# A change to a kernel

A Trainium2 kernel in raw Bass. Each change is traced through the code before it is run; then its result is given, and at the end why.

## The inputs

From the reference program:

~~~python
D_MODEL = 2048
BATCH = 1
SEQ = 256
DEPTH = 2
CHUNK = 64
N_A_LAYERS = DEPTH // 2
N_B_LAYERS = DEPTH - N_A_LAYERS
MEM_LEN = 256
MEM_HEADS = 4
MEM_WIDTH = D_MODEL // 4
MEM_HEAD_DIM = MEM_WIDTH // MEM_HEADS
MAIN_WIDTH = D_MODEL - MEM_WIDTH
SSM_HEAD_DIM = 64
SSM_HEADS = MAIN_WIDTH // SSM_HEAD_DIM
SSM_GROUPS = 4
SSM_STATE = 128
CONV_WIDTH = 4
SSM_CONV_DIM = MAIN_WIDTH + 2 * SSM_GROUPS * SSM_STATE
IN_A_WIDTH = MAIN_WIDTH + SSM_CONV_DIM + SSM_HEADS + MEM_WIDTH
DT_MIN = 1e-3
DT_MAX = 1e-1
ATTN_HEAD_DIM = 64
ATTN_HEADS = MAIN_WIDTH // ATTN_HEAD_DIM
KV_HEADS = 4
WINDOW = 128
WINDOW_CHUNKS = WINDOW // CHUNK
ROPE_THETA = 10000.0
IN_B_WIDTH = MAIN_WIDTH + MEM_WIDTH
KV_WIDTH = 2 * KV_HEADS * ATTN_HEAD_DIM
PEER_HEADS = 8
PEER_KEYS = 128
PEER_EXPERTS = PEER_KEYS * PEER_KEYS
PEER_QUERY_DIM = 128
PEER_TOPK = 16
PEER_BLOCK = 128
DEEPNORM_ALPHA = (2.0 * DEPTH) ** 0.25
DEEPNORM_BETA = (8.0 * DEPTH) ** -0.25
LN_EPS = 1e-5
RMS_EPS = 1e-5
~~~

The reference program's inputs, by name, type and shape:

~~~text
x: float32 [1, 256, 2048]
mem: float32 [1, 256, 2048]
positions: int32 [1, 256]
w_in_a: float32 [1, 2048, 4632]
conv_w: float32 [1, 4, 2560]
conv_b: float32 [1, 2560]
dt_bias: float32 [1, 24]
a_log: float32 [1, 24]
d_skip: float32 [1, 24]
ssm_norm_g: float32 [1, 1536]
w_kv_shared: float32 [2048, 512]
w_in_b: float32 [1, 2048, 2048]
attn_sinks: float32 [1, 24]
w_mem_kv: float32 [2, 2048, 1024]
w_out: float32 [2, 2048, 2048]
ln_g: float32 [2, 2, 2048]
ln_b: float32 [2, 2, 2048]
peer_wq: float32 [2, 2048, 1024]
peer_subkeys: float32 [2, 8, 2, 128, 64]
peer_u: float32 [2, 16384, 2048]
peer_v: float32 [2, 16384, 2048]
~~~

## The kernel

This version passes the check below. Parts that the changes do not touch are left out, as marked.

~~~python
import itertools
import concourse.bass as bass
from concourse import mybir
F32 = mybir.dt.float32
F32R = mybir.dt.float32r
U32 = mybir.dt.uint32
I32 = mybir.dt.int32
BF16 = mybir.dt.bfloat16
ALU = mybir.AluOpType
ACT = mybir.ActivationFunctionType
AX = mybir.AxisListType
P = 128
TOK = 256
NT = TOK // P
D = 2048
KC = D // P
PC = D // 2
RING = 4
RAW_SLABS = 3
ARENA = 30720
QX = 4
CQ = KC // QX
# ... lines 23 to 28 left out
CONV_W = 4
# ... lines 30 to 32 left out
PEER_H = 8
KEYS = 128
TOPK = 16
UNITS = NT * PEER_H
PITCH = TOK + 4
LPAD = CONV_W - 1
# ... lines 39 to 42 left out
S_MEM, S_INA, S_OUT, S_WQ, S_EXP, S_INB = 16, 36, KC, PEER_H, KEYS, 20
P_MEM = 0
P_INA = P_MEM + 2 * S_MEM
# ... lines 46 to 49 left out
P_INB = P_V0 + 2 * S_EXP
# ... lines 51 to 55 left out
T_MEM = 0
T_INA = T_MEM + S_MEM
T_WQ0 = T_INA + S_INA
T_U0 = T_WQ0 + S_WQ
T_INB = T_U0 + S_EXP
T_WQ1 = T_INB + S_INB
# ... lines 62 to 75 left out
NS = 64
# ... lines 77 to 99 left out
assert WQ_LOWS + "".join(map("".join, UNIT_FILL)).count("L") == 2 * S_WQ - RING + 2 * (HEAD_TRIPS - 1) * BODY
assert "".join(map("".join, UNIT_FILL)).count("D") + len(DOT_PIECE) * (SPREAD_END - SPREAD0) == PAIRS
# ... lines 102 to 107 stand in the diff
LATE_AT, EARLY_AT = 1, 1 + LATE
SLAB_TRIG, SLAB_VTR, SLAB_SIN, SLAB_ROPE, SLAB_KDUP = 2, 4, 4, 5, 7
SLAB_GROUP = 8
A_MEM, A_Z = XBC_C, XBC_C + MEM_HEADS
A_PLAIN = 12
YSQ_HEAD, SPLIT_HEAD = (9, 15, 21), (11, 17, 23)
A_EXP, A_ADT, A_CS, A_CB, A_XST, A_GROUP, A_SILU = 4, 9, 12, 22, 24, 27, 30
ROPES = 2 + MC
# ... lines 116 to 121 stand in the diff
            return p0 // 2 + (p - p0) % 2, (p - p0) // 2
    return p // 2, p % 2
def split_by(n):
    return 2 * n + 2 + (2 * n in PAIRED_FIRST + PAIRED_LAST)
# ... lines 126 to 129 left out
def ropes_at(k):
    return (0, 1) if k == SLAB_ROPE else (k - 1 - Q_SWA + 2,) if Q_SWA < k <= S_INB else ()
# ... lines 132 to 151 left out
def build(nc, dram):
# ... lines 153 to 205 left out
    psc = nc.psum_tensor("ps", [P, 8, 512], F32)
    ctxs.append(psc)
    ps = psc.__enter__()
    proj = A(0, S_INA, PITCH)
# ... lines 210 to 213 left out
    in_raw = A(24464, KC, TOK)
# ... lines 215 to 233 left out
    proj1 = A(9360, S_INB, TOK)
# ... lines 235 to 242 left out
    kvt_all = A(0, S_MEM, TOK)
# ... lines 244 to 274 left out
    hi_ready, lo_ready, piece_used = sem("hi_ready"), sem("lo_ready"), sem("piece_used")
    evac_done, cross_out, fold_done = sem("evac_done"), sem("cross_out"), sem("fold_done")
# ... lines 277 to 281 left out
    conv_done, silu_done = sem("conv_done"), sem("silu_done")
# ... lines 283 to 298 left out
    ident_ready = sem("ident_ready")
# ... lines 300 to 332 left out
    def with_sink(s, u):
        r, late = u // 2, u % 2
# ... lines 335 to 341 left out
    def _(sp):
        def slab(src, p):
# ... lines 344 to 367 left out
        for dst, name in ((iota, "iota"), (par[:, C_CONVW:C_COLS], "cols")):
            sp.dma_start(dst, dram[name]).then_inc(consts_in, 16)
# ... lines 370 to 379 left out
        sp.dma_start(spill[:, 0:1024], kvt_all[:, 8:12, :]).then_inc(spill_done, 16)
# ... lines 381 to 383 left out
        def experts(layer, u0, v0):
            row0 = layer * S_EXP
            def store(k):
                sp.wait_ge(evac_done, k + ((T_U0, T_U1)[layer] + 1))
# ... lines 388 to 412 left out
        sp.wait_ge(x_ready, QX * 4)
# ... lines 414 to 421 left out
        for q in range(QX):
            sp.wait_ge(xta_ready, 3 * 8 + 2 * (q + 1))
            sp.wait_ge(xtd_ready, 3 * 8 + 2 * (q + 1))
            sp.dma_start(dram["out"][:, q * CQ:(q + 1) * CQ, :], xt[:, q * CQ:(q + 1) * CQ, :]).then_inc(out_done, 16)
        sp.wait_ge(out_done, 16 * QX)
    @block.scalar
    def _(act):
        own = Chain(act, act_own)
        def hi(p, j):
            if p >= RING:
                act.wait_ge(piece_used, p - (RING - 1))
            n, _ = half_of(p)
            act.wait_ge(raw_full[n % RAW_SLABS], 16 * (n // RAW_SLABS + 1))
            if p == 1:
                act.wait_ge(half_in, 16)
# ... lines 437 to 460 stand in the diff
            act.wait_ge(piece_used, split_by(p0 // 2) if k == 0 else k * 2 + (p0 + 2))
            nc.scalar.activation(cross[:, 0:n], ps[:, bank, n:2 * n], ACT.Copy).then_inc(cross_out, 1)
        def copy_out(dst):
            def evac(k, bank):
                nc.scalar.activation(dst(k), ps[:, bank, 0:TOK], ACT.Copy).then_inc(evac_done, 1)
            return evac
        def n_stage(p0, n, source, done=0, source_ready=None):
# ... lines 468 to 484 stand in the diff
                                 ACT.Copy).then_inc(xh_ready, 1)
# ... lines 486 to 497 left out
        def pt_copy(layer, k):
# ... lines 499 to 503 left out
            nc.scalar.activation(pt[:, g % 2, :, 0:n], ps[:, 4:6, 0:n], ACT.Copy).then_inc(pt_evac, 1)
        def o_copy(layer, k, bank):
# ... lines 506 to 511 left out
            else:
                nc.scalar.activation(cat[:, MC + 2 * c:MC + 2 * c + 2, :],
                                     ps[:, bank, :].rearrange("p (a b) -> p a b", a=2),
                                     ACT.Copy, scale=1.0 / ALPHA).then_inc(o_evac, 1)
        def norm(n, p_end, p_next):
            if n < 3:
                hi(p_next, 0)
            for q in range(QX) if n % 2 else ():
                act.wait_ge(bank_ready, NORM_BANKS * n + 2 * q + 1)
                nc.scalar.activation(y_tile[NS:P, q * 512:(q + 1) * 512], ps[0:NS, q, :], ACT.Copy).then_inc(up_moved, 1)
# ... lines 522 to 531 left out
            def turned(q):
                act.wait_ge(xtr_ready, 8 * n + 2 * q + 1)
                for c in (4 * q, 4 * q + 1):
                    gain, shift = C_LN + 2 * n * KC + c, C_LN + (2 * n + 1) * KC + c
                    nc.scalar.activation(xt[:, c, :], ps[:, q, (c % 2) * TOK:(c % 2 + 1) * TOK], ACT.Identity,
                                         bias=par[:, shift:shift + 1], scale=par[:, gain:gain + 1])\
                        .then_inc(xta_ready, 1)
            def high(q):
                act.wait_ge(xta_ready, 8 * n + 2 * (q + 1))
                act.wait_ge(xtd_ready, 8 * n + 2 * (q + 1))
                nc.scalar.activation(xh[:, q * CQ:(q + 1) * CQ, :], xt[:, q * CQ:(q + 1) * CQ, :],
                                     ACT.Copy).then_inc(xh_ready, 1)
            for q in range(3):
                centred(q)
            turned(0)
            if n < 3:
# ... lines 548 to 557 stand in the diff
            turned(3)
            if n < 3:
                high(3)
        def scores_out(layer, h):
            act.wait_ge(sc_ready, PEER_H * layer + h + 1)
            b = 2 + 2 * (h % 3)
            nc.scalar.activation(sc.rearrange("p (t h) w k -> p t h w k", t=NT)[:, :, h],
                                 ps[:, b:b + 2, 0:TOK].rearrange("p w (t k) -> p t w k", t=NT),
                                 ACT.Copy).then_inc(sc_evac, 1)
        def queries(layer, p0, t0):
# ... lines 568 to 570 left out
            t_stage(p0, t0, S_WQ, copy_out(lambda k: qt[:, k, :]), done=RING, between=between, through=True)
# ... lines 572 to 578 stand in the diff
                    if stores:
                        act.wait_ge(h_stored[j], 16 * stores)
                nc.scalar.activation(h_kept[:, k, :] if kept else hring[:, j, :], ps[:, j, 0:ND],
                                     ACT.Gelu).then_inc(evac_done, 1)
            def gates_out(q):
                act.wait_ge(g_ready, q + (layer * QUADS + 1))
                nc.scalar.activation(gate_of[:, :, 4 * q:4 * q + 4],
                                     ps[:, 2 + q % 4, :].rearrange("p (t i) -> p i t", t=4)[:, KEPT:, :],
                                     ACT.Copy).then_inc(g_evac, 1)
# ... lines 588 to 597 left out
            def trip(i, slabs, first=False, spread=False, spread_first=False, exp_at=None, final=False):
                for s in range(slabs):
# ... lines 600 to 603 left out
                    ahead = [] if final and s == slabs - 1 else [2 * s + 2, 2 * s + 3]
# ... lines 605 to 621 left out
            for b in range(4):
                act.wait_ge(xr_ready, 4 * layer + b + 1)
                nc.scalar.activation(xrep[:, b * 512:(b + 1) * 512], ps[:, 2 + b, :], ACT.Copy).then_inc(xr_evac, 1)
# ... lines 625 to 627 left out
            for w in range(2):
                act.wait_ge(selt_ready, layer * 3 + w + 1)
                nc.scalar.activation(sel_t[:, w, :], ps[:, 2 + w, NS:TOK], ACT.Copy).then_inc(selt_evac, 1)
            act.wait_ge(selt_ready, layer * 3 + 3)
            nc.scalar.activation(gate_t, ps[:, 6, NS:TOK], ACT.Copy).then_inc(selt_evac, 1)
# ... lines 633 to 635 left out
            take_side(u0, S_EXP - 1, 1, ND)
            gelu(S_EXP - 1, S_EXP - 1)
            gates_out(QUADS - 1)
# ... lines 639 to 645 stand in the diff
                    if kept:
                        source = h_kept[:, i * 2 + s, :]
                    else:
                        act.wait_ge(act_ready, i * 2 + (layer * (S_EXP - KEPT) - KEPT + s + 1))
# ... lines 650 to 657 stand in the diff
            nc.scalar.activation(hid[:, :], hid[:, :], ACT.Gelu).then_inc(hidg_ready, 1)
# ... lines 659 to 662 left out
            nc.scalar.activation(low_t[0:NS, :], vacc[NS:P, :], ACT.Copy).then_inc(low_moved, 1)
# ... lines 664 to 666 left out
        hi(P_MEM, 0)
        high_quarter(0, 1)
        high_quarter(0, 2)
        hi(P_MEM + 1, 1)
        high_quarter(0, 3)
        hi(P_MEM + 2, 2)
        hi(P_MEM + 3, 3)
        def next_input(half):
            act.wait_ge(piece_used, P_MEM + 2 * S_MEM - 1 + half)
            for q in (2 * half, 2 * half + 1):
                high_quarter(1, q)
        act.wait_ge(l0_in, 32)
# ... lines 679 to 691 stand in the diff
        def beside_ina(k):
# ... lines 693 to 698 left out
            if k == A_ADT + 1:
                act.wait_ge(adt_ready, 1)
                nc.scalar.activation(adt_r[:, 0, :], dts[:, 6, :], ACT.Copy).then_inc(adth_ready, 1)
            if k == XBC_C:
                act.wait_ge(conv_done, 1)
                nc.scalar.activation(xc[:, MC:XBC_C, :], xc[:, MC:XBC_C, :], ACT.Silu).then_inc(silu_done, 1)
            if k == XBC_C + 1:
                nc.scalar.activation(xc[:, 0:MC, :], xc[:, 0:MC, :], ACT.Silu).then_inc(silu_done, 1)
            if k == A_CB:
                for g in range(GROUPS):
                    act.wait_ge(cb_ready, g + 1)
                    nc.scalar.activation(cbm[:, g, P:2 * P], ps[:, 2 + g, P:2 * P], ACT.Copy).then_inc(cbo_ready, 1)
# ... lines 711 to 720 left out
            if k == A_SILU - 1:
# ... lines 722 to 731 stand in the diff
            if g >= 2:
# ... lines 733 to 752 left out
        first_high = lambda k: nc.scalar.activation(act_h[:, k, :], cat[:, k, :], ACT.Copy).then_inc(acth_ready, 1)
# ... lines 754 to 771 left out
        def beside_inb(k):
# ... lines 773 to 775 left out
            if k == SLAB_VTR + 1:
                act.wait_ge(vtr1_ready, 1)
                nc.scalar.activation(vn1_mid[0:64, :], ps[0:64, 7, 0:TOK], ACT.Copy).then_inc(vn1_ready, 1)
                nc.scalar.activation(vn1[:, :, :], ps[:, 6, :].rearrange("p (a b) -> p a b", a=2), ACT.Copy)\
                    .then_inc(vn1_ready, 1)
            if k == SLAB_KDUP:
                for a in range(KV_HEADS // 2):
                    act.wait_ge(kdup_ready, 2 * a + 2)
                    nc.scalar.activation(kdup[:, 2 * a:2 * a + 2, :],
                                         ps[:, 4 + a, :].rearrange("p (a b) -> p a b", a=2),
                                         ACT.Copy).then_inc(kdup_evac, 1)
# ... lines 787 to 789 left out
            if 1 <= g < S_INB - SLAB_GROUP:
# ... lines 791 to 797 stand in the diff
        hi(P_OUT1 + 1, 1)
# ... lines 799 to 802 left out
        hi(P_OUT1 + 2, 2)
# ... lines 804 to 809 left out
        hi(P_OUT1 + 3, 3)
        n_stage(P_OUT1, S_OUT, lambda i, s: cat[:, i * 2 + s, :], done=1, source_ready=(o_evac, 16))
        norm(2, P_WQ1, P_WQ1)
        queries(1, P_WQ1, T_WQ1)
        experts(1, P_U1, P_V1, T_U1)
        norm(3, P_END, None)
    @block.tensor
# ... lines 817 to 827 stand in the diff
            side = ps[:, par_, n:2 * n]
            both = ps[:, par_, 0:2 * n].rearrange("p (a b) -> p a b", a=2)
            for e in range(2):
                j = (2 * s4 + e) % RING
                pe.wait_ge(lo_ready, piece + (e + 1))
                for k in range(KC // 2):
                    kc = e * (KC // 2) + k
                    if x_from is not None and kc % CQ == 0:
                        pe.wait_ge(x_ready, x_from + kc // CQ + 1)
                    w_hi, w_lo = (w[:, j, k * P:(k + 1) * P] for w in (wh, wl))
# ... lines 838 to 845 stand in the diff
            for q in range(3):
                turn(n, q)
            pe.wait_ge(evac_done, t0)
            for q in range(QX):
                for s in range(2):
                    j = q // 2 * 2 + s
                    pe.wait_ge(lo_ready, p0 + j + 1)
                    if s == 0:
                        pe.wait_ge(x_ready, x_from + q + 1)
# ... lines 855 to 857 left out
                    side = ps[:, s, TOK:]
# ... lines 859 to 883 stand in the diff
                if e and then is not None:
                    then()
                j = 2 * s + e
                pe.wait_ge(lo_ready, piece + (e + 1))
# ... lines 888 to 897 left out
                last.then_inc(piece_used, 1)
        def last_slabs_n(piece, chunk):
            def products(s, e, t, q):
# ... lines 901 to 903 left out
                first = mm(out, a_h, w_hi, False, False, skip_group_check=True)
# ... lines 905 to 908 left out
            pe.wait_ge(lo_ready, piece + 1)
            for t, q in banks:
                _, last = products(0, 0, t, q)
            last.then_inc(piece_used, 1)
            pe.wait_ge(actl_ready, chunk + 2)
            pe.wait_ge(lo_ready, piece + 2)
# ... lines 915 to 917 left out
            pe.wait_ge(lo_ready, piece + 4)
            for t, q in banks:
                final = (t, q) == banks[-1]
                first, used = products(0, 1, t, q)
                if (t, q) == banks[0]:
                    first.then_inc(piece_used, 1)
                _, last = products(1, 1, t, q)
                if final:
                    used.then_inc(piece_used, 1)
                last.then_inc(piece_used if final else bank_ready, 1)
# ... lines 928 to 934 left out
        def n_stage(k, p0, c0, n, then=None):
# ... lines 936 to 942 left out
        def slab_v(piece, chunk, dup, s):
# ... lines 944 to 946 left out
            for e in range(2):
                j = 2 * s + e
                pe.wait_ge(lo_ready, piece + (e + 1))
# ... lines 950 to 958 left out
        def last_slabs_v(piece, chunk, dup):
# ... lines 960 to 964 left out
            def whole(s, e, q):
                out, a_h, a_l = ps[:, 4 + 2 * e + q, :], ffn_h[:, s, NS:ND], ffn_l[:, s, NS:ND]
                w_hi, w_lo = (w[:, 2 * e + s, q * 512:(q + 1) * 512] for w in (wh, wl))
                first = mm(out, a_h, w_hi, False, False, skip_group_check=True)
# ... lines 969 to 985 left out
            for q in range(2):
                first = split(0, 1, q)
# ... lines 988 to 1066 left out
        def scores(layer, h, t0):
            if h == 0:
                pe.wait_ge(subk_in, 32 * (layer + 1))
            pe.wait_ge(evac_done, t0 + h + 1)
# ... lines 1071 to 1078 left out
        def queries(layer, p0, t0, x_count):
            first_pair(2 * layer, p0, t0, QX * (x_count - 1))
            for k in range(2, S_WQ):
# ... lines 1082 to 1088 stand in the diff
                if layer or q >= 4:
                    pe.wait_ge(g_evac, q + (layer * QUADS - 3))
# ... lines 1091 to 1095 left out
            def trip(i, slabs, first=False, spreads=False):
                for s in range(slabs):
                    then = None
                    if first and s == 0:
                        def then(e):
                            if e:
                                scores(layer, PEER_H - 1, t0 - S_WQ)
                    if spreads:
                        def then(e, s=s):
# ... lines 1105 to 1111 stand in the diff
            pe.wait_ge(sc_evac, PEER_H * (layer + 1))
            for b in range(4):
                for c in range(4):
                    for r in range(2):
                        last = mm(ps[r * NS:(r + 1) * NS, 2 + b, c * P:(c + 1) * P], xt[:, 4 * b + c, 0:NS], ident,
# ... lines 1117 to 1136 left out
            pe.wait_ge(gs_ready, layer + 1)
            inject(7)
# ... lines 1139 to 1145 stand in the diff
                inject(2 + q % 4)
# ... lines 1147 to 1153 stand in the diff
                pe.wait_ge(x_ready, QX + c // CQ + 1)
# ... lines 1155 to 1163 stand in the diff
                last = nc.tensor.transpose(ps[:, 2 + n, h * P:(h + 1) * P],
                                           kvt_all[:, 8 * (n // 2) + 4 + h, (n % 2) * P:(n % 2 + 1) * P], ident)
            last.then_inc(vtr_ready, 1)
        def turn_dt(e):
# ... lines 1168 to 1179 left out
        def beside_ina(k, e):
# ... lines 1181 to 1184 left out
            if k == A_CB and e:
                pe.wait_ge(silu_done, 1)
# ... lines 1187 to 1190 left out
            if k == A_XST and e:
                pe.wait_ge(silu_done, 2)
# ... lines 1193 to 1201 left out
            if k == A_GROUP and not e:
                pe.wait_ge(xdt_ready, 6)
                pe.wait_ge(evac_done, T_INA + A_MEM + 2)
                mem_scores(0, 0, 2)
            if k == A_GROUP + 1 and not e:
                pe.wait_ge(negm_ready, 1)
                pe.wait_ge(evac_done, T_INA + A_MEM + 4)
# ... lines 1209 to 1212 left out
            if k == A_GROUP + 2:
                if e:
# ... lines 1215 to 1226 stand in the diff
        def rows(h):
            if h >= 2:
# ... lines 1229 to 1254 left out
        for c in range(MC):
# ... lines 1256 to 1259 left out
            if c == 0:
                pe.wait_ge(evac_done, T_INA + S_INA)
# ... lines 1262 to 1287 left out
        n_stage(0, P_OUT0, 0, S_OUT, then=inject_rest)
        queries(0, P_WQ0, T_WQ0, 3)
        experts(0, P_U0, P_V0, T_U0)
        def beside_inb(k):
            if k == SLAB_VTR:
                pe.wait_ge(evac_done, T_INB + 4)
# ... lines 1294 to 1300 left out
            for n in ropes_at(k):
# ... lines 1302 to 1306 left out
                pe.wait_ge(evac_done, T_INB + c + 1)
                mm(ps[:, rot_bank(n), 0:TOK], rcon[:, 0:P], proj1[:, c, :], True, True).then_inc(rot_ready, 1)
# ... lines 1309 to 1314 left out
        def group_scores(g, bank):
            if g >= 1:
                pe.wait_ge(negm_ready, n0 + g)
            if g < 2:
                pe.wait_ge(evac_done, T_INB + Q_MEM + 2 * g + 2)
# ... lines 1320 to 1324 left out
        for k in range(2, S_INB):
            g = k - SLAB_GROUP
            def then(e, k=k, g=g):
# ... lines 1328 to 1334 left out
                if e == 1:
                    if g >= 1:
                        outs(1, g - 1, 6, n0 + g - 1)
# ... lines 1338 to 1344 stand in the diff
        outs(1, g - 1, 6, n0 + g - 1)
        pe.wait_ge(rope_done, g + 2)
# ... lines 1347 to 1370 left out
    def _(pool):
# ... lines 1372 to 1377 left out
        for layer in range(2):
            base = 2 * PAIRS * layer
            pool.wait_ge(evac_done, (T_U0, T_U1)[layer])
            nc.gpsimd.memset(xx[:, :, :, 0:NS].bitcast(F32), 0.0).then_inc(xz_ready, 1)
# ... lines 1382 to 1385 left out
            for j in range(PAIRS):
                gather(v_rows, base + PAIRS + j, j)
                if j == SLOTS - 1:
                    pool.wait_ge(slot_free, base + PAIRS)
                    nc.gpsimd.memset(vacc[NS:P, :], 0.0).then_inc(vacc_ready, 1)
                    pool.wait_ge(vacc_ready, layer + 1)
    @block.vector
    def _(dve):
        own = Chain(dve, dve_own, dve_settled)
        v = nc.vector
# ... lines 1396 to 1407 stand in the diff
            v.tensor_tensor(xl[:, part, :], src[:, part, :], xh[:, part, :].bitcast(F32), ALU.subtract)\
                .then_inc(x_ready, 1)
        def act_low(src, chunk, low_of, high_of):
            dve.wait_ge(acth_ready, chunk + 1)
            v.tensor_tensor(low_of, src, high_of.bitcast(F32), ALU.subtract).then_inc(actl_ready, 1)
        def split_n(p0, c0, n, source, done=0):
# ... lines 1414 to 1424 stand in the diff
            s = g % 3
            if k >= 3:
# ... lines 1427 to 1444 left out
        def normalise(layer, k):
# ... lines 1446 to 1451 left out
            if ATT[layer][k][0]:
                of, flat = den.rearrange("p (a b) -> p a b", a=2), both_heads(s)
                late, early = flat[:, :, LATE_AT:EARLY_AT], flat[:, :, EARLY_AT:EARLY_SINK]
                v.tensor_tensor(late, late, of[:, :, 1:2].broadcast_to([P, 2, LATE]), ALU.mult).then_inc(pn_ready, 1)
# ... lines 1456 to 1467 left out
        def norm(n, p_end, p_next):
            if n < 3:
                lo(p_next, 0)
            def summed(k):
                if k == NORM_BANKS:
                    dve.wait_ge(piece_used, p_end)
# ... lines 1474 to 1502 left out
            def turned(q):
                dve.wait_ge(xtr_ready, 8 * n + 2 * q + 2)
                for c in (4 * q + 2, 4 * q + 3):
                    gain, shift = C_LN + 2 * n * KC + c, C_LN + (2 * n + 1) * KC + c
                    v.tensor_scalar(xt[:, c, :], ps[:, 4 + q, (c % 2) * TOK:(c % 2 + 1) * TOK], par[:, gain:gain + 1],
                                    par[:, shift:shift + 1], ALU.mult, ALU.add).then_inc(xtd_ready, 1)
            for q in range(3):
                centred(q)
            turned(0)
            centred(3)
            if n < 3:
                low_quarter(xt, n + 2, 0)
# ... lines 1515 to 1529 stand in the diff
            def low(n):
                for _ in range(n):
                    k = next(at_piece)
                    lo(w0 + k, k % RING)
# ... lines 1534 to 1547 left out
            def unit(i):
                head, tail = i < UNITS, i > 0
                fills = UNIT_FILL[i] if head else UNIT_TAIL
                done = slice((i - 1) * TOPK, i * TOPK)
# ... lines 1552 to 1604 left out
                if head:
# ... lines 1606 to 1608 left out
                    if i == PEER_H:
                        v.scalar_tensor_tensor(out=idx_f, in0=sel[:, 0, 0:P], scalar=float(KEYS), in1=sel[:, 1, 0:P],
                                               op0=ALU.mult, op1=ALU.add).then_inc(sidx_ready, 1)
# ... lines 1612 to 1614 left out
            for i in range(UNITS + 1):
                if i == PEER_H + 2:
# ... lines 1617 to 1621 left out
                    v.tensor_scalar(idx[NS:P, :], ps[NS:P, 7, PAIRS:2 * PAIRS], float(layer * KEYS * KEYS), None,
                                    ALU.add).then_inc(idx_ready, 1)
# ... lines 1624 to 1638 left out
            def gate_kept(q):
                dve.wait_ge(g_evac, q + (layer * QUADS + 1))
                if q == 0:
                    dve.wait_ge(evac_done, (T_U0, T_U1)[layer] + KEPT)
# ... lines 1643 to 1670 left out
            v.tensor_copy(gate_s[NS:P, :], ps[NS:P, 7, PAIRS:2 * PAIRS]).then_inc(gs_ready, 1)
# ... lines 1672 to 1675 left out
            done = 0
            for k in range(S_EXP):
# ... lines 1678 to 1680 left out
                if k >= KEPT:
                    dve.wait_ge(h_loaded[k % BODY], 16 * (n // BODY + 1))
                    dve.wait_ge(actl_ready, c0 + k - 1)
# ... lines 1684 to 1691 stand in the diff
                if k == ACC_FROM:
# ... lines 1693 to 1697 left out
                for j in range(done, due):
# ... lines 1699 to 1701 left out
                    v.scalar_tensor_tensor(out=vacc, in0=rows_v, scalar=hid[:, j:j + 1], in1=vacc,
                                           op0=ALU.mult, op1=ALU.add).then_inc(slot_free, 1)
                done = due
                if k == S_EXP - 2:
# ... lines 1706 to 1713 stand in the diff
        low_quarter(in_raw, 0, 1)
        dve.wait_ge(ident_loaded, 16)
        v.tensor_copy(ident_r, ident_in).then_inc(ident_ready, 1)
        low_quarter(in_raw, 0, 2)
        lo(P_MEM + 1, 1)
# ... lines 1719 to 1728 stand in the diff
        dve.wait_ge(dtc_ready, 1)
# ... lines 1730 to 1732 left out
        own.mark(v.memset(proj[:, 0:XBC_C, 0:LPAD], 0.0))
# ... lines 1734 to 1741 left out
        def conv(c):
            own.sync()
            dve.wait_ge(evac_done, T_INA + c + 1)
            for k in range(CONV_W):
                src = proj[:, c, k:k + TOK]
# ... lines 1747 to 1753 left out
                else:
                    v.scalar_tensor_tensor(out=xc[:, c, :], in0=src, scalar=wk, in1=xc[:, c, :],
                                           op0=ALU.mult, op1=ALU.add).then_inc(conv_done, 1)
        def scale_xs(b):
            dve.wait_ge(xst_ready, b + 1)
            for t in range(NT):
# ... lines 1760 to 1765 left out
                    own.mark(ins)
# ... lines 1767 to 1776 stand in the diff
                    top(0, 1, 2)
                continue
            if k == 1:
# ... lines 1780 to 1782 left out
                own.link(v.tensor_tensor(row(0), dt_l, par[:, R_DTB:R_DTB + 24].unsqueeze(1).broadcast_to([P, NT, 24]), ALU.add))
                own.link(v.tensor_tensor(row(0), row(0), dt_h, ALU.add))
# ... lines 1785 to 1816 left out
            if k == A_GROUP - 1:
# ... lines 1818 to 1827 stand in the diff
                                            scalar=par[:, C_DSKIP + c:C_DSKIP + c + 1], in1=ps[:, c % 2, 0:TOK],
                                            op0=ALU.mult, op1=ALU.add))
            v.tensor_tensor(cat[:, c, :], cat[:, c, :], proj[:, A_Z + c, LPAD:LPAD + TOK],
# ... lines 1831 to 1872 left out
        both, turns, wide = ang[:, 0:2, :], ang[:, 4:6, :], ang[:, 6:8, :]
        angle = ang[:, 3, :].unsqueeze(1).broadcast_to([P, 2, TOK])
        def trig(part):
# ... lines 1876 to 1886 left out
            if part == 2:
                own.link(v.scalar_tensor_tensor(out=wide, in0=turns, scalar=-0.0019350051879882812, in1=wide,
                                                op0=ALU.mult, op1=ALU.add))
                own.link(v.scalar_tensor_tensor(out=both, in0=turns, scalar=-3.019916050561733e-07, in1=wide,
                                                op0=ALU.mult, op1=ALU.add))
                own.mark(v.tensor_scalar(ang[:, 0, :], ang[:, 0, :], 1.5707963267948966, 3.1415925, ALU.add, ALU.min))
                own.link(v.tensor_scalar(ang[:, 1, :], ang[:, 1, :], 0.0, 3.1415925, ALU.add, ALU.min))
                v.tensor_scalar(both, both, -3.1415925, None, ALU.max).then_inc(trig_in, 1)
        def rope(n):
# ... lines 1896 to 1898 left out
            dve.wait_ge(evac_done, T_INB + c + 1)
            own.link(v.tensor_tensor(rtmp[:, n % 2, 0, :], proj1[:, c, :], cs[:, 0, :], ALU.mult))
# ... lines 1901 to 1910 stand in the diff
            if p % 2 == 0 and g >= 0:
                top(1, g, 2)
            if p % 2 and k >= 0:
# ... lines 1914 to 1916 left out
                    rope(n)
# ... lines 1918 to 1927 stand in the diff
        top(1, g, 2)
# ... lines 1929 to 1931 left out
        lo(P_OUT1, 0)
        lo(P_OUT1 + 1, 1)
        first_low(0, S_OUT + S_EXP)
        lo(P_OUT1 + 2, 2)
        first_low(1, S_OUT + S_EXP)
        lo(P_OUT1 + 3, 3)
# ... lines 1938 to 1945 left out
def shape_constants():
# ... lines 1947 to 1962 left out
    late, early = mask[P:, TOK - LATE:], mask[:P, :P]
# ... lines 1964 to 2024 left out
~~~

## The check

Each version is built for the chip and then run in the instruction-level simulator with its race detector on. The run must end, and the outputs must be finite and agree with the reference within bounds. A version can fail by a data race, a semaphore race, a deadlock, NaN or inf, wrong values, a read of memory that it has not written, or a refusal by the build. The simulator fills memory that was never written with NaN and refuses most reads of bytes that still belong to an earlier tile.

## Change 1, to the kernel above

~~~diff
--- before.py
+++ after.py
@@ -102,6 +102,7 @@
 ACC_FROM, ACC_TO = 2, 119
 NORM_BANKS = 7
 PAIRED_FIRST = (P_WQ0, P_INB, P_WQ1)
+PAIR_ORDER = ((0,), (1, 2))
 PAIRED_LAST = (P_WQ0 - RING, P_INB - RING, P_WQ1 - RING, P_END - RING)
 LATE, SEEN = TOK - 64, TOK - 64 + P
 LATE_SINK, EARLY_SINK = 0, SEEN + 1
@@ -116,6 +117,8 @@
 ROT_BANK = (2, 3, 7)
 Q_MEM, Q_SWA = 4, 8
 ROPES = 2 + S_INB - Q_SWA
+def folded(slab):
+    return slab - T_WQ0 - (S_INB if slab >= T_WQ1 else 0)
 def half_of(p):
     for p0 in PAIRED_FIRST + PAIRED_LAST:
         if p0 <= p < p0 + RING:
@@ -437,24 +440,28 @@
             nc.scalar.activation(wh[:, j, :], raw_piece(p), ACT.Copy).then_inc(hi_ready, 1)
         def t_stage(p0, t0, n, evac, done=0, beside=None, last=None, between=None, through=False):
             def close(k, bank, *pieces):
-                take_side(p0, k, bank)
+                if evac is not None:
+                    take_side(p0, k, bank)
                 for q, j in pieces[:1]:
                     hi(q, j)
                 if between is not None:
                     between(k)
                 if last is not None and k == n - 1:
                     last(1)
-                act.wait_ge(fold_done, k + (t0 + 1))
-                evac(k, bank)
+                if evac is not None:
+                    act.wait_ge(fold_done, folded(t0) + k + 1)
+                    evac(k, bank)
                 for q, j in pieces[1:]:
                     hi(q, j)
-            for j in range(done, RING):
-                hi(p0 + j, j)
+            paired = p0 in PAIRED_FIRST
+            for j in range(done, RING + 2 * paired):
+                hi(p0 + j, j % RING)
             for k in range(n):
                 if last is not None and k == n - 1:
                     last(0)
                 q = 2 * k + RING
-                close(k, k % 2, *((p0 + q + e, (q + e) % RING) for e in range(2) if through or k < n - 2))
+                ahead = (through or k < n - 2) and not (paired and k == 0)
+                close(k, k % 2, *((p0 + q + e, (q + e) % RING) for e in range(2) if ahead))
                 if beside is not None:
                     beside(k)
         def take_side(p0, k, bank, n=TOK):
@@ -468,17 +475,15 @@
             for i in range(done, n // 2):
                 paired = i == n // 2 - 1
                 for s in range(2):
+                    for j in PAIR_ORDER[s] if paired else (2 * s, 2 * s + 1):
+                        hi(i * RING + p0 + j, j)
                     if paired:
-                        hi(i * RING + p0 + s, s)
                         act.wait_ge(piece_used, i * RING + p0 - 2 + 2 * s)
-                    else:
-                        for e in range(2):
-                            hi(i * RING + (p0 + 2 * s + e), 2 * s + e)
                     if source_ready is not None and i == done and s == 0:
                         act.wait_ge(*source_ready)
                     nc.scalar.activation(act_h[:, s, :], source(i, s), ACT.Copy).then_inc(acth_ready, 1)
-                for j in (2, 3) if paired else ():
-                    hi(i * RING + p0 + j, j)
+                if paired:
+                    hi(i * RING + p0 + RING - 1, RING - 1)
         def high_quarter(n, q):
             act.wait_ge(memx_in[q], 16 * (n + 1))
             nc.scalar.activation(xh[:, q * CQ:(q + 1) * CQ, :], in_raw[:, q * CQ:(q + 1) * CQ, :],
@@ -548,10 +553,9 @@
                 high(0)
             centred(3)
             turned(1)
+            turned(2)
             if n < 3:
                 high(1)
-            turned(2)
-            if n < 3:
                 high(2)
                 hi(p_next + 2, 2)
                 hi(p_next + 3, 3)
@@ -572,7 +576,7 @@
         def experts(layer, u0, v0, t0):
             def gelu(k, j):
                 j %= 2
-                act.wait_ge(fold_done, k + (t0 + 1))
+                act.wait_ge(fold_done, k + (folded(t0) + 1))
                 kept = k < KEPT
                 if not kept:
                     stores = layer * ((S_EXP - KEPT) // HOUT) + (k - KEPT) // HOUT
@@ -639,7 +643,7 @@
             def v_trip(i, kept):
                 paired = i == S_EXP // 2 - 1
                 for s in range(2):
-                    for j in (s,) if paired else (2 * s, 2 * s + 1):
+                    for j in PAIR_ORDER[s] if paired else (2 * s, 2 * s + 1):
                         hi(i * RING + v0 + j, j)
                     if paired:
                         act.wait_ge(piece_used, i * RING + v0 - 2 + 2 * s)
@@ -650,8 +654,8 @@
                         source = act_t[:, s, :]
                     nc.scalar.activation(ffn_h[:, s, :], source, ACT.Copy).then_inc(acth_ready, 1)
                     nc.scalar.activation(ffn_dup[:, s, :], source[:, 0:NS], ACT.Copy).then_inc(dup_ready, 1)
-                for j in (2, 3) if paired else ():
-                    hi(i * RING + v0 + j, j)
+                if paired:
+                    hi(i * RING + v0 + RING - 1, RING - 1)
             act.wait_ge(g_mul, QUADS * (layer + 1))
             v_trip(0, True)
             act.wait_ge(hid_ready, layer + 1)
@@ -679,13 +683,14 @@
         nc.scalar.activation(dtw_r[:, 0:KC, 0, :], dtw[:, :, :], ACT.Copy).then_inc(dtwh_ready, 1)
         nc.scalar.activation(dtw_r[:, KC:KC + 2, 0, :], dtw[:, 0:2, :], ACT.Copy).then_inc(dtwh_ready, 1)
         nc.scalar.activation(dtw_r[:, KC:KC + 2, 1, :], dtw[:, 0:2, :], ACT.Copy).then_inc(dtwh_ready, 1)
-        t_stage(P_MEM, T_MEM, S_MEM, copy_out(lambda k: kvt_all[:, k, :]), done=RING, last=next_input)
+        t_stage(P_MEM, T_MEM, S_MEM, None, done=RING, last=next_input)
         for j in range(RING):
             hi(P_INA + j, j)
         for n in range(4):
             act.wait_ge(vtr_ready, n + 1)
             dst = vn[:, n, :] if n < 2 else vn_spill[:, n - 2, :]
             nc.scalar.activation(dst, ps[:, 2 + n, :], ACT.Copy).then_inc(vn_ready, 1)
+        act.wait_ge(evac_done, T_MEM + 4)
         nc.scalar.activation(kvt[:, 0:4, :], kvt_all[:, 0:4, :], ACT.Copy).then_inc(vn_ready, 1)
         act.wait_ge(spill_done, 32)
         act.wait_ge(vn_ready, 5)
@@ -722,10 +727,11 @@
                 act.wait_ge(evac_done, T_INA + A_SILU)
                 early = proj[:, A_Z:A_SILU, LPAD:LPAD + TOK]
                 nc.scalar.activation(early, early, ACT.Silu).then_inc(silu_done, 1)
-        def ina_out(k, bank):
-            nc.scalar.activation(proj[:, k, LPAD:LPAD + TOK], ps[:, bank, 0:TOK],
-                                 ACT.Copy if k < A_SILU else ACT.Silu).then_inc(evac_done, 1)
-        t_stage(P_INA, T_INA, S_INA, ina_out, done=RING, beside=beside_ina)
+            if k >= A_SILU:
+                act.wait_ge(evac_done, T_INA + k + 1)
+                late = proj[:, k, LPAD:LPAD + TOK]
+                nc.scalar.activation(late, late, ACT.Silu).then_inc(silu_done, 1)
+        t_stage(P_INA, T_INA, S_INA, None, done=RING, beside=beside_ina)
         act.wait_ge(cs_evac, 1)
         def squares(g):
             act.wait_ge(y_done, GC * (g + 1))
@@ -791,7 +797,7 @@
                 pt_copy(1, g - 1)
             if 0 <= g < S_INB - SLAB_GROUP:
                 exps(1, g)
-        t_stage(P_INB, T_INB, S_INB, copy_out(lambda k: proj1[:, k, :]), done=RING, beside=beside_inb)
+        t_stage(P_INB, T_INB, S_INB, None, done=RING, beside=beside_inb)
         g = S_INB - SLAB_GROUP
         pt_copy(1, g - 1)
         hi(P_OUT1, 0)
@@ -817,11 +823,11 @@
     def _(pe):
         def mm(out, lhs, rhs, start, stop, **kw):
             return nc.tensor.matmul(out, lhs, rhs, start=start, stop=stop, **kw)
-        def fold(slab, par_, t0=0):
-            pe.wait_ge(cross_out, slab + 1)
+        def fold(side, par_, t0=0):
+            pe.wait_ge(cross_out, side + 1)
             mm(ps[:, par_, 0:TOK - t0], ident_r, cross[:, 0:TOK - t0], False, True, skip_group_check=True)\
                 .then_inc(fold_done, 1)
-        def slab_t(piece, slab, par_, s4, first=False, x_from=None, then=None, lone=False, t0=0, side_t0=None):
+        def slab_t(piece, slab, par_, s4, first=False, x_from=None, then=None, side_of=None, t0=0, side_t0=None):
             if not first:
                 pe.wait_ge(evac_done, slab - 1)
             n = TOK - t0
@@ -838,8 +844,8 @@
                     mm(both, w_hi, xx[:, kc, :, t0:], kc == 0, False, skip_group_check=True)
                     last = mm(side, w_lo, xh[:, kc, t0:], False, kc == KC - 1, skip_group_check=True)
                 last.then_inc(piece_used, 1)
-                if e == 0 and not lone:
-                    fold(slab - 1, 1 - par_, t0 if side_t0 is None else side_t0)
+                if e == 0 and side_of is not None:
+                    fold(side_of, 1 - par_, t0 if side_t0 is None else side_t0)
                 if then is not None:
                     then(e)
         def first_pair(n, p0, t0, x_from):
@@ -859,25 +865,20 @@
                     both = ps[:, s, :].rearrange("p (a b) -> p a b", a=2)
                     for k in range(CQ):
                         kc = q * CQ + k
-                        if q == QX - 1 and s == 1 and k == CQ - 1:
-                            fold(t0, 0)
+                        if n != 1 and q == QX - 1 and s == 1 and k == CQ - 1:
+                            fold(folded(t0), 0)
                         w_hi, w_lo = (w[:, j, kc % (KC // 2) * P:(kc % (KC // 2) + 1) * P] for w in (wh, wl))
                         mm(both, w_hi, xx[:, kc, :, :], kc == 0, False, skip_group_check=True)
                         last = mm(side, w_lo, xh[:, kc, :], False, kc == KC - 1, skip_group_check=True)
                     if q % 2:
                         last.then_inc(piece_used, 1)
-        def t_stage(p0, t0, n, x_count, closed=True, second=None):
-            lead = t0 == 0
+        def t_stage(p0, t0, n, x_count, second=None):
             for s in range(2):
-                if lead and s == 1:
-                    pe.wait_ge(ident_ready, 1)
-                slab_t(p0 + 2 * s, t0 + s, s, s, first=lead, x_from=QX * (x_count - 1) if s == 0 else None,
-                       lone=s == 0, then=second if s else None)
+                slab_t(p0 + 2 * s, t0 + s, s, s, first=t0 == 0, x_from=QX * (x_count - 1) if s == 0 else None,
+                       then=second if s else None)
             with pe.Fori(1, n // 2) as i:
                 for s in range(2):
                     slab_t(i * RING + (p0 + 2 * s), i * 2 + (t0 + s), s, s)
-            if closed:
-                fold(t0 + n - 1, 1)
         def slab_n(piece, chunk, s, then=None):
             pe.wait_ge(actl_ready, chunk + 1)
             for e in range(2):
@@ -1082,7 +1083,7 @@
                 def then(e, k=k):
                     if e or k == 2:
                         scores(layer, k - 2 + e, t0)
-                slab_t(p0 + 2 * k, t0 + k, k % 2, k, then=then)
+                slab_t(p0 + 2 * k, t0 + k, k % 2, k, then=then, side_of=folded(t0) + k - 1)
         def experts(layer, u0, v0, t0):
             def spread(q):
                 pe.wait_ge(hot_ready, 4 * (q + (layer * QUADS + 1)))
@@ -1105,7 +1106,7 @@
                             if 2 * s + e in Q_PIECE:
                                 spread((i - SPREAD0) * Q_TRIP + Q_PIECE.index(2 * s + e))
                     slab_t(i * (2 * slabs) + (u0 + 2 * s), i * slabs + (t0 + s), s % 2, s, then=then,
-                           t0=NS, side_t0=0 if first and s == 0 else None)
+                           side_of=i * slabs + (folded(t0) + s - 1), t0=NS, side_t0=0 if first and s == 0 else None)
             def replicate(values):
                 mm(ps[:, 7, 0:P], rep, values, True, True).then_inc(rep_ready, 1)
             trip(0, BODY, first=True)
@@ -1139,7 +1140,7 @@
             inject(6)
             pe.wait_ge(evac_done, t0 + S_EXP - 1)
             inject(0)
-            fold(t0 + S_EXP - 1, 1, NS)
+            fold(folded(t0) + S_EXP - 1, 1, NS)
             for q in range(QUADS - 4, QUADS):
                 pe.wait_ge(g_evac, layer * QUADS + q + 1)
                 pe.wait_ge(g_mul, layer * QUADS + q + 1)
@@ -1147,7 +1148,7 @@
             pe.wait_ge(evac_done, t0 + S_EXP)
             inject(1)
             v_stage(layer, v0, (layer + 1) * S_OUT + layer * S_EXP)
-        t_stage(P_MEM, T_MEM, S_MEM, 1, closed=False)
+        t_stage(P_MEM, T_MEM, S_MEM, 1)
         pe.wait_ge(dtw_ready, 1)
         for c in range(KC):
             if c % CQ == 0:
@@ -1155,9 +1156,8 @@
             w = dtw_f[:, c * 2 * SSM_HEADS:c * 2 * SSM_HEADS + P]
             mm(ps[:, 6, 0:TOK], w, xh[:, c, :], c == 0, False)
             last = mm(ps[:, 6, 0:TOK], w, xl[:, c, :], False, c == KC - 1)
-            if c == CQ - 1:
-                fold(T_MEM + S_MEM - 1, 1)
         last.then_inc(dtc_ready, 1)
+        pe.wait_ge(ident_ready, 1)
         pe.wait_ge(evac_done, T_MEM + S_MEM)
         for n in range(4):
             for h in range(MEM_HEADS):
@@ -1215,12 +1215,11 @@
                     outs(0, 1, 7, 0)
                 else:
                     turns(0, 1)
-        t_stage(P_INA, T_INA, A_PLAIN, 2, closed=False, second=turn_dt)
+        t_stage(P_INA, T_INA, A_PLAIN, 2, second=turn_dt)
         for k in range(A_PLAIN, S_INA):
             def beside(e, k=k):
                 beside_ina(k, e)
             slab_t(P_INA + 2 * k, T_INA + k, k % 2, k, then=beside)
-        fold(T_INA + S_INA - 1, 1)
         pe.wait_ge(o_evac, 2)
         pe.wait_ge(cs_evac, 1)
         pe.wait_ge(adtr_ready, 1)
@@ -1338,7 +1337,6 @@
                     beside_inb(k)
             slab_t(P_INB + 2 * k, T_INB + k, k % 2, k, then=then)
         g = S_INB - SLAB_GROUP
-        fold(T_INB + S_INB - 1, 1)
         turns(1, g - 1)
         beside_inb(S_INB)
         group_scores(g, 2)
@@ -1396,12 +1394,9 @@
         def lo(p, j):
             dve.wait_ge(hi_ready, p + 1)
             v.tensor_tensor(wl[:, j, :], raw_piece(p), wh[:, j, :].bitcast(F32), ALU.subtract).then_inc(lo_ready, 1)
-        def split_t(p0, n, done=0):
-            for p in range(p0 + done, p0 + 2 * n):
-                lo(p, p % RING)
-        def low_x(src, n):
-            for q in range(QX):
-                low_quarter(src, n, q)
+        def sum_out(p0, k, dst):
+            dve.wait_ge(piece_used, p0 + 2 * k + 2)
+            v.tensor_reduce(dst, ps[:, k % 2, :].rearrange("p (a t) -> p t a", a=2), AX.X, ALU.add).then_inc(evac_done, 1)
         def low_quarter(src, n, q):
             part = slice(q * CQ, (q + 1) * CQ)
             dve.wait_ge(xh_ready, QX * n + q + 1)
@@ -1414,11 +1409,11 @@
             for i in range(done, n // 2):
                 paired = i == n // 2 - 1
                 for s in range(2):
-                    for j in (s,) if paired else (2 * s, 2 * s + 1):
+                    for j in PAIR_ORDER[s] if paired else (2 * s, 2 * s + 1):
                         lo(i * RING + p0 + j, j)
                     act_low(source(i, s), i * 2 + (c0 + s), act_l[:, s, :], act_h[:, s, :])
-                for j in (2, 3) if paired else ():
-                    lo(i * RING + p0 + j, j)
+                if paired:
+                    lo(i * RING + p0 + RING - 1, RING - 1)
         def top(layer, k, bank):
             swa, c = ATT[layer][k]
             g = ATT0[layer] + k
@@ -1515,15 +1510,14 @@
             if n == 1:
                 lo(p_next + 1, 1)
             turned(1)
+            turned(2)
             if n < 3:
                 low_quarter(xt, n + 2, 1)
-            turned(2)
-            if n < 3:
                 low_quarter(xt, n + 2, 2)
                 lo(p_next + 2, 2)
-                lo(p_next + 3, 3)
             turned(3)
             if n < 3:
+                lo(p_next + 3, 3)
                 low_quarter(xt, n + 2, 3)
         def experts(layer, w0, v0, c0):
             at_piece, at_dot = itertools.count(RING), itertools.count()
@@ -1684,8 +1678,8 @@
                     v.tensor_tensor(source, hring[:, k % BODY, :], gate_of[:, k - KEPT, :],
                                     ALU.mult).then_inc(act_ready, 1)
                 paired = k >= S_EXP - 2
-                for e in range(1 if paired else 2):
-                    lo(v0 + (S_EXP + k - 2 if paired else 2 * k + e), s if paired else (2 * k + e) % RING)
+                for j in PAIR_ORDER[s] if paired else (2 * s, 2 * s + 1):
+                    lo(v0 + 2 * (k - s) + j, j)
                 if k >= KEPT:
                     dve.wait_ge(act_ready, n + 1)
                 act_low(source, c0 + k, ffn_l[:, s, :], ffn_h[:, s, :])
@@ -1706,8 +1700,7 @@
                     dve.wait_ge(low_moved, layer + 1)
                     own.mark(v.tensor_tensor(y_tile[0:NS, :], vacc[0:NS, :], low_t[0:NS, :], ALU.add))
             assert done == PAIRS
-            for j in (2, 3):
-                lo(v0 + 2 * S_EXP - RING + j, j)
+            lo(v0 + 2 * S_EXP - 1, RING - 1)
         v.memset(epsc, EPS).then_inc(eps_set, 1)
         low_quarter(in_raw, 0, 0)
         lo(P_MEM, 0)
@@ -1719,10 +1712,19 @@
         low_quarter(in_raw, 0, 3)
         lo(P_MEM + 2, 2)
         lo(P_MEM + 3, 3)
-        split_t(P_MEM, S_MEM, done=RING)
+        def mem_out(k):
+            sum_out(P_MEM, k, kvt_all[:, k, :])
+        for k in range(S_MEM - 2):
+            lo(P_MEM + 2 * k + RING, 2 * k % RING)
+            mem_out(k)
+            lo(P_MEM + 2 * k + RING + 1, (2 * k + 1) % RING)
+        mem_out(S_MEM - 2)
         dve.wait_ge(dtwh_ready, 3)
         v.tensor_tensor(dtw_r[:, 0:KC, 1, :], dtw[:, :, :], dtw_r[:, 0:KC, 0, :].bitcast(F32), ALU.subtract).then_inc(dtw_ready, 1)
-        low_x(in_raw, 1)
+        for q in range(QX):
+            low_quarter(in_raw, 1, q)
+            if q == QX // 2 - 1:
+                mem_out(S_MEM - 1)
         own.mark(v.memset(lcon[:, 2, :], 1.0 / (GC * P)))
         for j in range(RING):
             lo(P_INA + j, j)
@@ -1767,10 +1769,13 @@
                 else:
                     own.sync()
                     ins.then_inc(xdt_ready, 1)
+        def ina_out(k):
+            sum_out(P_INA, k, proj[:, k, LPAD:LPAD + TOK])
         for p in range(RING, 2 * S_INA):
             lo(P_INA + p, p % RING)
             k = (p - RING) // 2
             if p % 2 == 0:
+                ina_out(k)
                 if k == A_GROUP - 1:
                     top(0, 0, 2)
                 if k == A_GROUP:
@@ -1818,10 +1823,12 @@
                 normalise(0, 0)
             if k == A_GROUP:
                 normalise(0, 1)
+        ina_out(S_INA - 2)
+        ina_out(S_INA - 1)
         dve.wait_ge(evac_done, T_INA + S_INA)
         dve.wait_ge(cbo_ready, GROUPS)
         dve.wait_ge(cbm_ready, GROUPS)
-        dve.wait_ge(silu_done, 3)
+        dve.wait_ge(silu_done, 3 + S_INA - A_SILU)
         def gate_y(c):
             dve.wait_ge(y_ready, 2 * c + 2)
             own.link(v.scalar_tensor_tensor(out=cat[:, c, :], in0=xc[:, c, :],
@@ -1901,10 +1908,14 @@
             dve.wait_ge(rot_ready, n + 1)
             own.link(v.tensor_tensor(rtmp[:, n % 2, 1, :], ps[:, rot_bank(n), 0:TOK], cs[:, 1, :], ALU.mult))
             v.tensor_tensor(proj1[:, c, :], rtmp[:, n % 2, 0, :], rtmp[:, n % 2, 1, :], ALU.add).then_inc(rope_done, 1)
+        def inb_out(k):
+            sum_out(P_INB, k, proj1[:, k, :])
         for p in range(RING, 2 * S_INB):
             lo(P_INB + p, p % RING)
             k = (p - RING) // 2
             g = k + 1 - SLAB_GROUP
+            if p % 2 == 0 and k >= 0:
+                inb_out(k)
             if p % 2 == 0 and k > Q_SWA:
                 for n in ropes_at(k):
                     rope(n)
@@ -1918,10 +1929,12 @@
                 if g >= 0:
                     normalise(1, g)
         g = S_INB - SLAB_GROUP
+        inb_out(S_INB - 2)
         for n in ropes_at(S_INB - 2):
             rope(n)
         top(1, g - 1, 2)
         normalise(1, g - 1)
+        inb_out(S_INB - 1)
         for k in (S_INB - 1, S_INB):
             for n in ropes_at(k):
                 rope(n)
~~~

### Trace

**1. Inventory.**
- Constants: `PAIR_ORDER` and `folded(slab)` are new.
- ACT `t_stage`: `evac=None` skips `take_side`, the `fold_done` wait and the copy. Paired stages issue six `hi` up front.
- ACT n_stage and v_trip, with DVE `split_n` and the v loop: the last trip takes pieces 0, then 1 and 2, then 3.
- Norm: `turned(2)` moves earlier, and DVE's `lo(p_next+3,3)` moves after `turned(3)`.
- Experts: fold counts go through `folded`.
- MEM, INA and INB: ACT no longer evacuates. A later in-place Silu covers k >= 30, and `kvt` gets an `evac_done` wait.
- PE: `fold(side)`, `side_of` replaces `lone`, closing folds are removed, `first_pair` folds only for n != 1, and the `ident_ready` wait moves.
- DVE: `sum_out` reduces the two halves of bank k%2, waits on `piece_used` and increments `evac_done`. It is called as `mem_out`, `ina_out` and `inb_out`. The final `silu_done` count becomes 3+6.

**2. Fold numbering.** T_MEM=0, T_INA=16, T_WQ0=52, T_U0=60, T_INB=188, T_WQ1=208, T_U1=216. `folded(52)`=0, `folded(60)`=8, `folded(208)`=136, `folded(216)`=144. The folded slabs of layer 0 number 8+128=136, so layer 1 continues at 136. For slab k in queries, `side_of=folded(t0)+k-1` folds the previous slab. The first experts slab gives 8-1=7, the last query side. `cross_out` and `fold_done` counts agree.

**3. MEM stage.** Could DVE and ACT wait on each other?
- k=0: DVE runs `lo(4,0)`, which needs `hi(4)` and so `piece_used >= 1`. `mem_out(0)` then waits 2.
- PE slab 0 uses pieces 0 and 1, both split before the loop. Slab 1 uses 2 and 3, also ready. Slab 2 waits `evac_done >= 1`, which `mem_out(0)` gives.
- k=7: `lo(18)`, then `mem_out(7)` waits 16. Slab 7 uses pieces 14 and 15, split at k=5.
- Last: `mem_out(14)` waits 30, and `mem_out(15)` waits 32 after `low_quarter(in_raw,1,1)`. That quarter needs ACT's `next_input(0)`, at `piece_used` 31. Slab 15 needs only `evac_done >= 14`, from `mem_out(13)`.

No cycle. Slab 0 here is unpaired, so count 2 is its completion. `sum_out` reads all 512 fp32 of one bank: main in 0:256, side in 256:512, which is the sum the fold formed.

**4. The `kvt_all` readers.** ACT's `kvt` copy now has `wait_ge(evac_done, T_MEM + 4)`, while PE waits `evac_done >= 16` before transposing. The spill's own wait is left out.

**5. INA.** P_INA is in neither `PAIRED_FIRST` nor `PAIRED_LAST`. `ina_out(0)` at p=4 waits P_INA+2, after pieces 0 and 1. At k=30, ACT waits `evac_done` T_INA+31. DVE issues `ina_out(30)` at p=64 after `lo(P_INA+64)`, and the matching `hi` comes in `close(30)` before `beside(30)`. For k=35, `ina_out(35)` follows the loop and needs only `piece_used` P_INA+72. Silu increments are 3 plus 6 (k=30..35), and DVE waits for 9. Several DVE helpers in this loop are left out.

**6. Operand legality of `sum_out`.** It has one PSUM input and an fp32-sized SBUF output, and VectorE reads PSUM and reduces along the free dimension. The dtype of the views from `A` is left out. That closes it on the printed lines.

**7. INB, first slab.** P_INB is in `PAIRED_FIRST`. Is `p0+2k+2` still the completion count of slab 0?
- `first_pair` runs q=0..3, s=0..1, with `j = q // 2 * 2 + s`, and increments `piece_used` when `q % 2`.
- q=1, s=0: P_INB+1, piece 0. q=1, s=1: P_INB+2, piece 1.
- q=2: pieces 2 and 3, kc 8..11, written to banks 0 and 1, no increment.
- q=3, s=0: P_INB+3, slab 0 finished (kc 15, side `stop` there). q=3, s=1: P_INB+4, slab 1 finished.

`half_of` agrees: p-p0=0 and 2 belong to slab 0. `split_by` does too, adding 1 for a paired start, so the removed `take_side` waited P_INB+3. `sum_out(P_INB,0)` waits only P_INB+2.

**8. Does another wait close it?** Before `inb_out(0)`, DVE runs `lo(P_INB+4, 0)`, needing `hi_ready >= P_INB+5`. ACT's `hi(P_INB+4)` waits `piece_used >= p-3 = P_INB+1`. That is below P_INB+2. The removed fold gave the only other completion signal: for n=1, `first_pair` skips it and ACT no longer waits `fold_done`. DVE's last norm work, `low_quarter(xt,3,3)`, is what PE's q=3 awaits through `x_ready`, so it precedes the q=3 matmuls and does not follow them. Trig and rope work starts at later slabs. DVE statements between the norm and the loop are partly left out; the printed ones hold definitions.

So DVE may read bank 0 while PE writes kc 8..15 of slab 0 into it. The Trainium skill's PSUM page says a TensorE write and a VectorE read of one bank and quadrant at once is a collision. The value would also be a partial sum.

**9. Slab 1 and later.** `inb_out(1)` waits P_INB+4, its true completion. Slab 2 waits `evac_done >= T_INB+1`, which the early reduce satisfies, though PE's own order puts slab 2 after slab 0. Middle k=10: wait P_INB+22, correct. Last: `inb_out(19)` waits P_INB+40. The last four INB pieces are not paired, since `PAIRED_LAST` holds P_INB-RING, which belongs to the stage before.

**10. Paired last trips.** ACT does `hi` 0, waits piece_used base-2, writes `act_h[0]`; then `hi` 1 and 2, waits base, writes `act_h[1]`; then `hi` 3. `hi` 2 needs `piece_used` base-1, reached by the preceding trip. DVE mirrors the order. DVE's `lo(p_next+3)` after `turned(3)` needs `hi(p_next+3)`, which ACT issues before its own `turned(3)`. No cycle.

**11. Weighing.** The stages before INB hold on the printed lines. The one fault is the count P_INB+2, one short of slab 0's completion in an interleaved pair. No printed wait orders the reduce after the q=2 and q=3 matmuls, so the race detector is expected to report bank 0, before wrong values reach the comparison.

Verdict before the run: it fails with a data race (chance of passing: 6 in 100).

### Result

The version failed with a data race.

~~~text
PsumBankConflict: PSUM bank conflict (core 0): DVE READ(ps) and the earlier PE WRITE(ps) both use PSUM bank 0, partitions 0-31, and nothing orders them: the earlier instruction is PE instruction #9932 and engine DVE is only synchronized with PE instructions through #9924.
Prior Instruction I-14608 :  PE Matmult out=[dt.float32@ps_set+256:[[4096, 128], [1, 256]]] in=[dt.float32r@xx_50_set+5632:[[8192, 128], [1, 256]], dt.float32r@wl_53_set+2432:[[4096, 128], [1, 128]]] start_tensor_calc=False stop_tensor_calc=False tile_size=(128, 128) tile_position=(0, 0) 
Current Instruction I-24486 : DVE TensorReduce wait:S[piece_used]>=666 out=[dt.float32@arena_49_set+9360:[[30720, 128], [1, 256]]] in=[dt.float32@ps_set:[[4096, 128], [1, 256], [256, 2]]] op=AluOpType.add axis=AxisListType.X  update:S[evac_done]++1
~~~

## Trying a fix

Step 7 found it: `piece_used`>=666 is P_INB+2, with P_INB 664. PE #9932, `wl` offset 2432 (piece 2), is kc 11 into bank 0; DVE's order ends at #9924, eight matmuls earlier. `sum_out` must use the paired completion count that `split_by` gives, 667.

~~~diff
--- before.py
+++ after.py
@@ -1396,5 +1396,5 @@
             v.tensor_tensor(wl[:, j, :], raw_piece(p), wh[:, j, :].bitcast(F32), ALU.subtract).then_inc(lo_ready, 1)
         def sum_out(p0, k, dst):
-            dve.wait_ge(piece_used, p0 + 2 * k + 2)
+            dve.wait_ge(piece_used, split_by(p0 // 2 + k))
             v.tensor_reduce(dst, ps[:, k % 2, :].rearrange("p (a t) -> p t a", a=2), AX.X, ALU.add).then_inc(evac_done, 1)
         def low_quarter(src, n, q):
~~~

`split_by` adds one only for INB slab 0; MEM, INA and the other INB slabs keep their counts, since no other entry of the paired lists falls in those stages. Count 667 needs pieces 2 and 3 and the last x quarter, all split by DVE in the norm before this wait, so no cycle arises. What remains is a hidden later fault: ACT now runs ahead in INB, and some of its lines there are left out. Chance of passing: 77 in 100.

The patched version passed the check.

The run confirms that the one changed wait closes the reported conflict and that no second fault shows in this check; the patched version was not run on a chip. It cures the fault: only INB's first reduce waits for one more count, and no part of the change is lost. The forecast's worry about ACT in INB rested on left-out lines; the run showed no fault there. No other printed caller needs mending.

## Why change 1 failed

A read that needs the finished sum in a PSUM bank must be ordered after the last write of that sum. For the first slab of an interleaved pair, the `piece_used` count that marks this write is one higher than for an unpaired slab. Before the change two waits kept this: `take_side` for the side half, `fold_done` for the evacuation.

The fault can also show on a chip (not run): the sum may be partial, and by the Trainium skill's PSUM page the colliding reader mostly gets wrong data.

The trace in hindsight. The forecast was right, for the real cause. Step 7 decided it by counting through `first_pair`, and step 8 by testing whether another wait closed the gap.

A false statement stands in step 1, which says "Paired stages issue six `hi` up front". All three stages in `PAIRED_FIRST` are called with `done=RING`, so `range(done, RING + 2 * paired)` gives two, pieces 4 and 5. Nothing later used the six.

Steps 4, 5, 6 and 8 lean partly on left-out lines. The failing run settles step 8's doubt about unseen DVE statements: none orders the reduce. The passing patched version supports the closures of MEM, INA and the paired last trips for the simulator.

To carry over. When a PSUM read moves to another engine or gets a new semaphore threshold, recount that threshold for each stage that calls it, especially one whose first two slabs are interleaved, and compare it with the count in the wait that was removed.
